# A change to a kernel

A Trainium2 kernel in raw Bass. Each change is traced through the code before it is run; then its result is given, and at the end why.

## The inputs

From the reference program:

~~~python
D_MODEL = 1024
BATCH = 1
SEQ = 512
DEPTH = 1
CHUNK = 64
N_META = 16
Q_BLOCK = 128
EPS = 1e-6
ROPE_THETA = 10000.0
CONV_W = 256
CONV_K = 3
MLA_HEADS = 8
QK_NOPE = 64
QK_ROPE = 32
QK_HEAD = QK_NOPE + QK_ROPE
V_HEAD = 64
MLA_W = MLA_HEADS * V_HEAD
Q_RANK = 256
KV_RANK = 128
RET_HEADS = 4
RET_HEAD = 64
RET_W = RET_HEADS * RET_HEAD
D_MIX = CONV_W + MLA_W + RET_W
IN_SPLITS = (CONV_W, CONV_W, CONV_W, CONV_W, Q_RANK, KV_RANK, QK_ROPE, MLA_W, RET_W, RET_W, RET_W, RET_W)
D_IN = int(np.sum(IN_SPLITS))
IN_OFFSETS = tuple(int(o) for o in np.cumsum(IN_SPLITS)[:-1])
MEM_LEN = 256
GLA_HEADS = 4
GLA_DK = D_MODEL // 8
GLA_DV = D_MODEL // 4
GLA_GATE_RANK = 16
GLA_GATE_TEMP = 16.0
GLA_CHUNK = 64
DSA_HEADS = 8
DSA_KV_HEADS = 2
DSA_HEAD_DIM = 128
IDX_HEADS = 8
IDX_DIM = 64
IDX_TOPK_MAX = 256
MEM_HEADS = 4
MEM_HEAD_DIM = D_MODEL // 4
N_GROUPS = 4
EXPERTS_PER_GROUP = 4
N_EXPERTS = N_GROUPS * EXPERTS_PER_GROUP
EXPERT_TOPK = 2
D_EXPERT = D_MODEL // 4
def setup_inputs(seed=0):
    out = dict(first_inputs(seed))
    for name, value in second_inputs(seed + 1).items():
        if name != "x":
            out[name + "_2"] = value
    return out
def setup_inputs(seed=0):
    import zlib
    import numpy as np
    out = dict(_drawn_inputs(seed))
    spreads = {}
    factors = {'conv_b': 3.946,
     'q_a_norm': 5.877,
     'kv_a_norm': 3.555,
     'q_norm': 8.0,
     'k_norm': 4.273,
     'g_mem_2': 6.32,
     'gla_norm_2': 31.957,
     'dsa_q_norm_2': 28.918,
     'dsa_k_norm_2': 26.239,
     'idx_k_norm_2': 14.692,
     'mem_q_norm_2': 8.0,
     'mem_k_norm_2': 7.805,
     'b_r1_2': 61.921,
     'b_r2_2': 56.877,
     'b_gla_a2_2': 3.387,
     'g_ffn_2': 8.0}
    for name, (base, spread) in spreads.items():
        noise = np.random.default_rng([zlib.crc32(name.encode()), seed]).standard_normal(out[name].shape)
        drawn = base * np.exp(spread * noise) if base else spread * noise
        out[name] = jnp.asarray(drawn.astype(out[name].dtype))
    for name, factor in factors.items():
        out[name] = (out[name] * factor).astype(out[name].dtype)
    return out
~~~

## The kernel

This version passes the check below. Parts that the changes do not touch are left out, as marked.

~~~python
from contextlib import ExitStack
import numpy as np
import concourse.bass as bass
from concourse import mybir
F32 = mybir.dt.float32
F32R = mybir.dt.float32r
ALU = mybir.AluOpType
ACTF = mybir.ActivationFunctionType
X = mybir.AxisListType.X
P = 128
D = 1024
KC = D // P
SEQ = 512
NT = SEQ // P
# ... lines 15 to 18 left out
QKN, QKR, VH = 64, 32, 64
QKH = QKN + QKR
MLA_H = 8
RET_H, RET_D = 4, 64
# ... lines 23 to 28 left out
N_EXP = 16
# ... lines 30 to 32 left out
RAW_SLOTS = 4
# ... lines 34 to 49 left out
        self.count = dict.fromkeys(sections, 0)
        self.section = sections[0]
        self.at = {}
        self.known = known.setdefault(engine, {})
        self.ends = known.setdefault(engine + " ends", {})
    def done(self, *keys):
        self.count[self.section] += 1
        for key in keys:
            assert key not in self.at, key
            self.at[key] = (self.section, self.count[self.section])
        return self.sems[self.section], 1
    def after(self, *key):
        section, value = self.known.get(key, (self.section, 1)) if not self.ends else self.known[key]
        return self.sems[section], value
def weight_items(w):
    items = {}
    def add(name, src, cols, chunks=KC, per=2):
# ... lines 67 to 129 left out
E_UNITS = 6
# ... lines 131 to 134 left out
META_COLS = {"ret_qk": slice(256, 512), "ret_vz": slice(0, 256)}
# ... lines 136 to 152 left out
    pairs, turns = MLA_H // 2, MLA_H // 2 * NT
# ... lines 154 to 163 left out
    order = [("mla_transposes", 0), ("mla_transposes", 1)]
# ... lines 165 to 189 left out
    for i, step in enumerate(these):
# ... lines 191 to 195 left out
def make_order():
    order = [("constants",), ("norm", "h"), ("turn_h", "meta"), ("turn_h", 0), ("turn_h", 1)]
# ... lines 198 to 204 left out
    last = item("w_out1")
# ... lines 206 to 228 left out
    gates, turns = item("gate10"), item("mem_q1")
# ... lines 230 to 243 left out
    tiles = [[("part", "w_out21", u, b) for u in range(KC // 2)] for b in range(NT)]
    order += tiles[0] + tiles[1] + [("ffn_tile", 0)] + tiles[2] + [("router", 0), ("ffn_tile", 1)]
    order += tiles[3][:1] + [("router", 1), ("ffn_tile", 2)] + tiles[3][1:] + [("router", 2), ("ffn_tile", 3), ("router", 3)]
    order += [("route", 0), ("sort",), ("weights", 4), ("perm", 0, 0, 1, 2, 3), ("route", 1)]
    order += [("resort", 0, i) for i in range(4)] + [("combine_s", 0)] + [("permT", 0, j) for j in range(2)]
# ... lines 249 to 270 stand in the diff
    return ["start"] + [step[1] for step in order if step[0] == "section"] + ["overflow"]
NORMS = {"h": "ln_w", "h2": "g_mix_2", "mem": "g_mem_2"}
def program(nc, w, out, known):
    order = make_order()
    items = weight_items(w)
    units, first_unit = [], {}
    for step in order:
# ... lines 278 to 283 left out
    expert_unit = len(units)
    for e in range(N_EXP):
        units += items[f"expert{e}"] + items[f"down{e}0"] + items[f"down{e}1"]
    with ExitStack() as ctx:
        base = 16512
        def sb(name, shape, at_kb, dt=F32):
            assert base + at_kb * 1024 + 4 * int(np.prod(shape[1:])) <= nc.sbuf_usable_end, name
            return nc.alloc_sbuf_tensor_at(name, shape, dt, offset=base + round(at_kb * 32) * 32)
        def semaphore(name):
            return ctx.enter_context(nc.semaphore(name))
        ps = ctx.enter_context(nc.psum_tensor("ps", [P, 8, 512], F32))
# ... lines 295 to 300 left out
        mix_hi = sb("mix_hi", [P, KC, SEQ], 81, F32R)
        mix_lo = sb("mix_lo", [P, KC, SEQ], 97, F32R)
        x1 = sb("x1", [P, NT, D], 113)
        gains = sb("gains", [P, 64], 129)
        ident = sb("ident", [P, P], 129.25)
# ... lines 306 to 311 left out
        SC = 134.5
# ... lines 313 to 412 left out
        m_probT = sb("m_probT", [P, 2, MEM], 116)
        xs_hi = sb("xs_hi", [P, NT, D], SC, F32R)
# ... lines 415 to 422 stand in the diff
        e_silu = sb("e_silu", [P, D_EXP], SC + 66)
# ... lines 424 to 430 stand in the diff
        before_r = sb("before_r", [P, P], SC + 40, F32R)
        ones_r = sb("ones_r", [P, P], SC + 40.5, F32R)
        over = sb("over", [P, NT, N_EXP], SC + 69.125)
        gain_pairs = sb("gain_pairs", [P, KC], SC + 72.9375)
# ... lines 435 to 452 left out
        gain_in = semaphore("gain_in")
        w_landed = [semaphore(f"w_landed{i}") for i in range(RAW_SLOTS)]
# ... lines 455 to 458 left out
        landed, total, raw_last, raw_before = [], [0] * RAW_SLOTS, {}, []
        for g, (_, _, pieces) in enumerate(units):
            total[raw_at(g)] += 16 * len(pieces)
            landed.append(total[raw_at(g)])
# ... lines 463 to 468 stand in the diff
        x_home = semaphore("x_home")
        mask_in = semaphore("mask_in")
        gains_in = [semaphore(f"gains_in{i}") for i in range(2)]
        zeroed = semaphore("zeroed")
        x_in = [semaphore(f"x_in{i}") for i in range(NT + 1)]
# ... lines 474 to 480 stand in the diff
        ACT = Progress(nc, ctx, "scalar", sections, known)
        DVE = Progress(nc, ctx, "vector", sections, known)
# ... lines 483 to 485 left out
        NORM_TILES = {"h": [(x1[:, t, :], xs[:, t, :], P) for t in range(NT)] + [(meta[:, :], metas[:, :], N_META)],
# ... lines 487 to 542 left out
        def paired_rows(k):
            return slice(2 * P * (k // 2) + k % 2, 2 * P * (k // 2) + 2 * P, 2)
# ... lines 545 to 641 left out
        def _(sp):
# ... lines 643 to 646 left out
            for g, (chunks, n, pieces) in enumerate(units):
                if g == 4:
# ... lines 649 to 652 left out
                    sp.dma_start(qk_gain[:, 1, :], w["k_norm"][0].partition_broadcast(P)).then_inc(rope_in, 16)
                if raw_before[g] is not None:
                    sp.wait_ge(*low_by(raw_before[g]).after("w_lo", raw_before[g]))
                if g == first_unit["mem_kv1"] + 2:
                    for t in range(NT):
                        sp.wait_ge(*DVE.after("x", "w_out1", t))
                        sp.dma_start(out[0, P * t:P * (t + 1), :], x1[:, t, :]).then_inc(x_away, 16)
                if g == first_unit["w_out20"]:
                    sp.wait_ge(x_away, 16 * NT)
# ... lines 662 to 667 stand in the diff
                        sp.dma_start(raw_slot(g)[:, a:b], src).then_inc(w_landed[raw_at(g)], 16)
                    else:
                        sp.dma_start(slot[:, :, a:b], src).then_inc(w_landed[raw_at(g)], 16)
            for n in range(2):
                for t in range(NT):
                    sp.wait_ge(*DVE.after("x", N_EXP - 1, t, n))
                    sp.dma_start(out[0, P * t:P * (t + 1), 512 * n:512 * n + 512],
                                 x1[:, t, 512 * n:512 * n + 512]).then_inc(stored, 16)
            sp.wait_ge(stored, 32 * NT)
        @block.gpsimd
        def _(pool):
# ... lines 679 to 708 left out
            for step, *a in order:
# ... lines 710 to 719 left out
                elif step == "small":
                    split_low(min(expert_unit, first_unit[a[0]] + 3))
                elif step == "part" and a[2] == 0:
# ... lines 723 to 728 stand in the diff
                    pool.tensor_tensor(xs_lo[:, t, :], x1[:, t, :], xs_hi[:, t, :].bitcast(F32),
                                       ALU.subtract).then_inc(*POOL.done(("xs_lo", t)))
        n_gain_dmas = len(GAINS) // 2 + 1
        @block.tensor
        def _(pe):
            readers = {b: [] for b in range(8)}
            def claim(bank, *who):
                for engine, key in readers[bank]:
                    pe.wait_ge(*engine.after(*key))
                readers[bank] = list(who)
# ... lines 739 to 742 left out
            def small_item(name):
# ... lines 744 to 763 left out
                for t in range(NT + meta):
                    rows = P if t < NT else N_META
                    tr = pe.transpose(ps[0:rows, 5, n * t:n * t + n], small_t[0:n, P * t:P * t + rows], ident[0:n, 0:n])
# ... lines 767 to 777 left out
            def part(name, u, b):
# ... lines 779 to 789 left out
                if name in META_COLS and b == "meta":
                    claim(4, (DVE, ("meta_add", name, u)))
                    cols = META_COLS[name]
# ... lines 793 to 1076 left out
            def mem_turn(j):
                pe.wait_ge(*DVE.after("m_norm", j))
                claim(5, (ACT, ("m_PT", j)))
                for b in range(2):
                    tr = pe.transpose(ps[:, 5, P * b:P * b + P], m_prob[:, j % 3, P * b:P * b + P], ident[:, :])
# ... lines 1082 to 1093 left out
            def ffn_tile(t):
                pe.wait_ge(*DVE.after("x", "w_out21", t))
                for k in range(KC):
# ... lines 1097 to 1099 left out
                    tr = pe.transpose(ps[:, bank, P * (k % 4):P * (k % 4) + P], x1[:, t, P * k:P * k + P], ident[:, :])
                    if k % 4 == 3:
                        tr.then_inc(*PE.done(("tileT", t, k // 4), *([("tileT", t)] if k == KC - 1 else [])))
            def router(t):
# ... lines 1104 to 1107 left out
                for k in range(KC):
# ... lines 1109 to 1111 left out
                    mm = pe.matmul(ps[:, t, 0:20], act_lo[:, k, rows], router_w[:, k, 0:20], start=False, stop=(k == KC - 1),
                                   skip_group_check=True)
                mm.then_inc(*PE.done(("routed", t)))
            def sort():
# ... lines 1116 to 1118 left out
                pe.matmul(ps[:, 6, 0:N_EXP * NT], before_r[:, :], hot[:, :, :].rearrange("p t n -> p (t n)"), start=True, stop=False,
                          skip_group_check=True)
                for t in range(1, NT):
                    for b in range(t):
                        mm = pe.matmul(ps[:, 6, N_EXP * t:N_EXP * (t + 1)], ones_r[:, :], hot[:, b, :], start=False, stop=(b == t - 1),
                                       skip_group_check=True)
                mm.then_inc(*PE.done(("ranks",)))
            def counts():
                claim(4, (DVE, ("most",)))
                for t in range(NT):
                    mm = pe.matmul(ps[:, 4, 0:N_EXP], ones_r[:, :], hot[:, t, :], start=(t == 0),
                                   stop=(t == NT - 1), skip_group_check=True)
# ... lines 1131 to 1137 stand in the diff
                        if k == 0:
                            pe.wait_ge(*DVE.after("perm", pair, t))
                            pe.wait_ge(*(POOL if t < NT - 1 else DVE).after("xs_lo", t))
                        for x in (xs_hi, xs_lo):
                            mm = pe.matmul(ps[:, bank, cols], x[:, t, paired_rows(k)], perm[:, t, :],
                                           start=(t == 0 and x is xs_hi), stop=(t == NT - 1 and x is xs_lo), skip_group_check=True)
                mm.then_inc(*PE.done(("resorted", pair, i)))
            def combine_sorted(pair):
                pe.wait_ge(*DVE.after("combine_lo"))
                for t in range(NT):
                    pe.wait_ge(*DVE.after("perm", pair, t))
                bank = job_bank["combine_s", pair]
# ... lines 1150 to 1159 stand in the diff
                for t in range(NT):
                    pe.wait_ge(*DVE.after("perm", pair, t))
                    tr = pe.transpose(ps[:, bank, P * t:P * t + P], perm[:, t, P * j:P * j + P].bitcast(F32), ident[:, :])
                tr.then_inc(*PE.done(("perm_turned", pair, j)))
            def up(e):
                g0 = expert_unit + E_UNITS * e
                pair, bank = e // 2, e % 2
# ... lines 1167 to 1173 stand in the diff
                    mm = product(ps[:, bank, :], mix_hi[:, k, at:at + P], mix_lo[:, k, at:at + P], wh, wl, k == 0, k == KC - 1)
                    if k % 2:
                        mm.then_inc(*PE.done(("unit", g0 + k // 2), *([("up", e)] if k == KC - 1 else [])))
            def turn(e):
                pe.wait_ge(*DVE.after("hid", e))
                claim(4, (DVE, ("hid_lo", e)))
                for c in range(2):
                    tr = pe.transpose(ps[:, 4, P * c:P * c + P], hid[:, e % 2, P * c:P * c + P], ident[:, :])
                tr.then_inc(*PE.done(("turn", e)))
            def down(e):
                pe.wait_ge(*DVE.after("hid_lo", e))
                for n in range(2):
# ... lines 1186 to 1192 left out
                    mm.then_inc(*PE.done(("unit", g), ("down", e, n)))
            def unsort(e0, count, t, n):
                bank = job_bank["unsort", e0, count, t, n]
                claim(bank, (DVE, ("x", e0, t, n)))
                for e in range(e0, e0 + count):
                    pe.wait_ge(*ACT.after("permT", e // 2, e % 2))
# ... lines 1199 to 1206 stand in the diff
                with pe.If_ne(active[0], 0):
                    PE.section = "overflow"
# ... lines 1209 to 1220 stand in the diff
                        for t in range(NT):
                            if t == 0:
                                pe.wait_ge(*DVE.after("o_w_lo", e, E_UNITS - 1))
# ... lines 1224 to 1231 left out
                            for c in range(2):
                                tr = pe.transpose(ps[:, 1, P * c:P * c + P], hid[:, 0, P * c:P * c + P], ident[:, :])
# ... lines 1234 to 1255 left out
            def mix_ret():
                for c in range(4, 6):
                    bank = 6 + c % 2
                    claim(bank, (DVE, ("mix_lo", 2 + c)))
                    for t in range(NT):
                        pe.wait_ge(*DVE.after("y_ret", t))
                        tr = pe.transpose(ps[:, bank, P * t:P * t + P], y_ret[:, t, P * (c - 4):P * (c - 3)], ident[:, :])
# ... lines 1263 to 1265 left out
            for step, *a in order:
# ... lines 1267 to 1338 left out
                elif step == "combine_s":
# ... lines 1340 to 1342 left out
                    active = load_flags(pe, "pe")
                elif step == "resort":
# ... lines 1345 to 1350 stand in the diff
                    turn(*a)
                elif step == "down":
                    down(*a)
                elif step == "unsort":
                    unsort(*a)
# ... lines 1356 to 1360 left out
        def _(act):
# ... lines 1362 to 1396 left out
            def norm(name):
# ... lines 1398 to 1404 left out
                for k in range(KC):
                    act.wait_ge(*PE.after("T", name, k))
                    nc.scalar.activation(hi[:, k, off:off + n], ps[:, 4 + k % 4, 0:n], ACTF.Copy,
                                         scale=col(NORMS[name], k)).then_inc(*ACT.done(("hi", name, k)))
# ... lines 1409 to 1426 left out
            def evict(name, b):
# ... lines 1428 to 1462 left out
                elif name.startswith("w_ukv"):
# ... lines 1464 to 1466 left out
                    nc.scalar.activation(dst[:, :, 0:QKN], src[:, :, 0:QKN], ACTF.Copy,
                                         scale=ss[0:rows, 2, NT + b:NT + b + 1]).then_inc(*ACT.done(("k_raw", n, b)))
# ... lines 1469 to 1524 left out
            def resort(pair, i):
                if pair >= 2:
                    act.wait_ge(*PE.after("up", 2 * pair - 3))
                act.wait_ge(gain_in, 16)
                act.wait_ge(*PE.after("resorted", pair, i))
                for k in (2 * i, 2 * i + 1):
# ... lines 1531 to 1536 stand in the diff
                    act.wait_ge(*PE.after("spent", 2 * pair - 3))
                nc.scalar.activation(permT[:, pair % 2, j, :], ps[:, job_bank["permT", pair, j], :],
                                     ACTF.Copy).then_inc(*ACT.done(("permT", pair, j)))
            def up(e):
                act.wait_ge(*PE.after("up", e))
                if e:
                    act.wait_ge(*DVE.after("hid", e - 1))
                act.wait_ge(*DVE.after("combine_s", e // 2))
# ... lines 1545 to 1567 stand in the diff
                        for i in range(E_UNITS):
                            if i == 4:
                                act.wait_ge(*DVE.after("o_w_lo", e, 3))
                            slot = raw[:, i % RAW_SLOTS, :].rearrange("p (k n) -> p k n", k=2)
                            for a, b, src in units[expert_unit + E_UNITS * e + i][2]:
                                if i < 4:
                                    act.dma_start(raw[:, i % RAW_SLOTS, a:b], src).then_inc(over_in, 16)
                                else:
                                    act.dma_start(slot[:, :, a:b], src).then_inc(over_in, 16)
# ... lines 1577 to 1580 left out
                        for t in range(NT):
# ... lines 1582 to 1584 left out
                            nc.scalar.activation(e_silu[:, :], ps[:, 0, 0:D_EXP], ACTF.Silu,
                                                 scale=combine[:, t, N_EXP:N_EXP + 1]).then_inc(*ACT.done(("o_silu", e, t)))
# ... lines 1587 to 1696 left out
            def mem_scores(j):
# ... lines 1698 to 1700 left out
                nc.scalar.activation(m_prob[:, j % 3, :], ps[:, 4, 0:MEM], ACTF.Exp, bias=sm[:, 1, j:j + 1],
                                     scale=q_scale("mem", j), accum_out=sm[:, 2, j:j + 1]).then_inc(*ACT.done(("m_exp", j)))
# ... lines 1703 to 1713 left out
            def mix_mem():
# ... lines 1715 to 1718 left out
            def mem_squares():
# ... lines 1720 to 1743 left out
            def route(part):
# ... lines 1745 to 1750 left out
            def loads(section):
# ... lines 1752 to 1754 left out
                elif section == "experts":
                    act.dma_start(r_bias[:, 0:4], w["b_r1_2"][0].partition_broadcast(P)).then_inc(route_in, 16)
# ... lines 1757 to 1762 stand in the diff
                act.wait_ge(*PE.after("T", "h", KC - 1))
                act.wait_ge(*PE.after("T", "h", "meta"))
# ... lines 1765 to 1817 left out
            def mix_mla():
                act.wait_ge(*DVE.after("y", "mla", MLA_H // 2 - 1))
                act.wait_ge(*PE.after("O", "mla", MLA_H // 2 * NT - 1))
                for c in range(4):
                    nc.scalar.activation(mix_hi[:, 2 + c, :], z_mla[:, c, :], ACTF.Copy).then_inc(*ACT.done(("mix_hi", 2 + c)))
            def mix_ret():
                for c in range(4, 6):
                    act.wait_ge(*PE.after("mixT", 2 + c))
                    nc.scalar.activation(mix_hi[:, 2 + c, :], ps[:, 6 + c % 2, :], ACTF.Copy,
                                         scale=col("ret_norm")).then_inc(*ACT.done(("mix_hi", 2 + c)))
            steps = {"mla_sums": mla_sums, "mla_scores": mla_scores, "mla_turn": mla_turn, "ret_start": ret_start,
                     "ret_values": ret_values, "ret_turn": ret_turn, "ret_norm": ret_norm, "mix_mla": mix_mla, "mix_ret": mix_ret, "gla_low": gla_low, "gla_decays": gla_decays,
                     "gla_turn": gla_turn, "gla_values": gla_values, "mix": mix, "idx_key": idx_key, "idx_norm": idx_norm,
# ... lines 1831 to 1837 stand in the diff
                if step == "part" and a[0].startswith("gate") and a[1] == a[2] == 0:
                    b, n = int(a[0][4]), int(a[0][5])
# ... lines 1840 to 1884 left out
        def _(dve):
# ... lines 1886 to 1927 left out
            def low_part(key, lo, src, hi, gain=1.0):
                return dve.scalar_tensor_tensor(lo, src, gain, hi.bitcast(F32), ALU.mult,
                                                ALU.subtract).then_inc(*DVE.done(key))
# ... lines 1931 to 2242 left out
            def mix_mem():
# ... lines 2244 to 2246 left out
            def route(part):
# ... lines 2248 to 2254 left out
                def one(row):
# ... lines 2256 to 2287 left out
                link(dve.tensor_copy(combine[:, :, N_EXP:N_EXP + 1], ss[:, 2, 0:4].unsqueeze(2)))
                link(dve.tensor_tensor(four(11), four(11), one(9), ALU.mult))
                link(dve.tensor_tensor(four(7), four(7), four(11), ALU.add))
                link(dve.tensor_tensor(four(7), four(7), one(12), ALU.mult))
# ... lines 2292 to 2300 stand in the diff
                dve.tensor_tensor(xs_lo[:, NT - 1, :], x1[:, NT - 1, :], xs_hi[:, NT - 1, :].bitcast(F32),
                                  ALU.subtract).then_inc(*DVE.done(("xs_lo", NT - 1)))
                dve.wait_ge(*PE.after("ranks"))
                dve.wait_ge(*DVE.after("hot"))
                dve.scalar_tensor_tensor(so[:, :, :], ps[:, 6, 0:NT * N_EXP].rearrange("p (t n) -> p t n", n=N_EXP), 1.0,
                                         hot[:, :, :].bitcast(F32),
# ... lines 2307 to 2313 stand in the diff
                    dve.wait_ge(*DVE.after("so"))
                    dve.wait_ge(sort_in, 32)
                for t in tiles:
                    for j in range(2):
                        op = dve.tensor_scalar(perm[:, t, P * j:P * j + P], iota[:, :], so[:, t, 2 * pair + j:2 * pair + j + 1], None,
                                               ALU.is_equal)
                    op.then_inc(*DVE.done(("perm", pair, t)))
            def most_rows():
                dve.wait_ge(*PE.after("counts"))
                dve.tensor_reduce(most[:, 0:1], ps[:, 4, 0:N_EXP], X, ALU.max).then_inc(*DVE.done(("most",)))
# ... lines 2324 to 2327 left out
            def combine_sorted(pair):
                bank = job_bank["combine_s", pair]
# ... lines 2330 to 2348 stand in the diff
                if e >= 2:
                    dve.wait_ge(*PE.after("turn", e - 2))
                dve.tensor_tensor(hid[:, e % 2, :], ps[:, e % 2, D_EXP:2 * D_EXP], e_silu[:, :], ALU.mult).then_inc(*DVE.done(("hid", e)))
            def turn(e):
                dve.wait_ge(*PE.after("turn", e))
                if e >= 2:
                    dve.wait_ge(*PE.after("down", e - 2, 1))
                dve.tensor_copy(hid_hi[:, e % 2, :], ps[:, 4, 0:D_EXP]).then_inc(*DVE.done(("hid_hi", e)))
                dve.wait_ge(*DVE.after("hid_hi", e))
                dve.scalar_tensor_tensor(hid_lo[:, e % 2, :], ps[:, 4, 0:D_EXP], 1.0, hid_hi[:, e % 2, :].bitcast(F32),
                                         ALU.mult, ALU.subtract).then_inc(*DVE.done(("hid_lo", e)))
            def down(e):
# ... lines 2361 to 2368 stand in the diff
                x = x1[:, t, 512 * n:512 * n + 512]
                dve.tensor_tensor(x, ps[:, job_bank["unsort", e0, count, t, n], :], x, ALU.add).then_inc(*DVE.done(("x", e0, t, n)))
            def overflow():
                active = load_flags(dve, "dve")
                with dve.If_ne(active[0], 0):
# ... lines 2374 to 2376 left out
                    dve.tensor_tensor(over[:, :, :], over[:, :, :], combine[:, :, 0:N_EXP], ALU.mult).then_inc(*DVE.done(("o_c",)))
# ... lines 2378 to 2545 left out
            def mix_mla():
                for c in range(4):
                    dve.wait_ge(*ACT.after("mix_hi", 2 + c))
                    low_part(("mix_lo", 2 + c), mix_lo[:, 2 + c, :], z_mla[:, c, :], mix_hi[:, 2 + c, :])
            def mix_ret():
                for c in range(4, 6):
                    dve.wait_ge(*ACT.after("mix_hi", 2 + c))
                    low_part(("mix_lo", 2 + c), mix_lo[:, 2 + c, :], ps[:, 6 + c % 2, :], mix_hi[:, 2 + c, :], col("ret_norm"))
            steps = {"router_weights": router_weights, "ffn_tile": ffn_tile, "router": router, "top_round": top_round, "norm": norm, "norm_scale": norm_scale, "conv": conv, "latent_sums": latent_sums, "mla_sums": mla_sums,
                     "mla_norm": mla_norm, "mla_scores": mla_scores, "mla_turn": mla_turn, "mla_values": mla_values,
                     "ret_scores": ret_scores, "mla_prob": mla_prob, "ret_norm": ret_norm, "mix_mla": mix_mla, "mix_ret": mix_ret, "gla_decays": gla_decays,
# ... lines 2557 to 2563 stand in the diff
            for step, *a in order:
                if step == "constants":
                    dve.memset(ss[:, 0:3, 0:NT + 1], 1.0).then_inc(*DVE.done(("ss0", "h")))
# ... lines 2567 to 2599 left out
def constants():
# ... lines 2601 to 2620 left out
    mm = np.arange(N_META)[:, None]
    decay_m = np.stack([np.exp(g * (c + N_META - mm)) for g in log_g]) * RET_D ** -0.5
    j, i = np.arange(P)[:, None], np.arange(P)[None, :]
    return {
        "c_ident": np.eye(P, dtype=f),
        "c_gla_mask": ((j // CHUNK == i // CHUNK) & (i >= j)).astype(f),
        "c_dsa_mask": np.where(i <= j, 0.0, MASKED).astype(f),
        "c_mla_mask": np.where((np.arange(P)[:, None] < CHUNK) & (np.arange(L)[None, :] >= L - CHUNK), MASKED, 0.0).astype(f),
        "c_rope": rope.astype(f),
        "c_decay": decay.astype(f),
        "c_decay_m": decay_m.astype(f),
        "c_iota": np.arange(SEQ, dtype=f),
        "c_before": (j < i).astype(f),
        "c_scan": np.tile((np.arange(SEQ) % CHUNK != 0).astype(f), (P, 1)),
    }
def kernel(**inputs):
    import concourse.bacc as bacc
    from concourse.bass_utils import run_bass_kernel_spmd
    arrays = {name: np.ascontiguousarray(a) for name, a in inputs.items()}
# ... lines 2640 to 2652 left out
~~~

## The check

Each version is built for the chip and then run in the instruction-level simulator with its race detector on. The run must end, and the outputs must be finite and agree with the reference within bounds. A version can fail by a data race, a semaphore race, a deadlock, NaN or inf, wrong values, a read of memory that it has not written, or a refusal by the build. The simulator fills memory that was never written with NaN and refuses most reads of bytes that still belong to an earlier tile.

## Change 1, to the kernel above

~~~diff
--- before.py
+++ after.py
@@ -249,22 +249,29 @@
     order += [("counts",), ("perm", 1, 0, 1, 2, 3), ("weights", 8)]
     for e in range(N_EXP):
         pair = e // 2
-        gather = [("resort", pair + 1, 0), ("resort", pair + 1, 1), ("combine_s", pair + 1), ("resort", pair + 1, 2), ("resort", pair + 1, 3)]
+        gather = [("combine_s", pair + 1), ("gather", pair + 1)] if pair + 1 < N_EXP // 2 else []
+        rows = [("xturn", pair + 1, j, i) for j in range(2) for i in range(2)]
         turns = [("permT", pair + 1, j) for j in range(2)]
-        if e < 2:
-            jobs = [gather, turns][e]
+        back = [("unsort", e - 2 - e % 2, 2, t, n) for t in ((2, 3) if e % 2 else (0, 1)) for n in range(2)] if e >= 2 else []
+        wanted = [("weights", E_UNITS * e + 9 + i) for i in range(4)]
+        order += [("up", e), wanted[0]] + back[:2] + [wanted[1]] + back[2:]
+        if e == 0:
+            order += gather
+        if e % 2 and pair + 1 < N_EXP // 2:
+            order += rows[:2] + [("turn", e), wanted[2]] + rows[2:] + turns
         elif e == N_EXP - 1:
-            jobs = [("unsort", e - 1, 1, t, n) for n in range(2) for t in range(NT)]
-        elif e % 2:
-            jobs = gather + turns
+            one = [("unsort", e - 1, 1, t, n) for n in range(2) for t in range(NT)]
+            order += one[:3] + [("turn", e), wanted[2]] + one[3:]
         else:
-            jobs = [("unsort", e - 2, 2, t, n) for t in range(NT) for n in range(2)]
-        at = (len(jobs) + 1) // 2
-        wanted = [("weights", E_UNITS * e + 9 + i) for i in range(4)]
-        order += [("up", e), wanted[0]] + jobs[:at - 1] + [wanted[1]] + jobs[at - 1:at] + [("turn", e), wanted[2]]
-        order += jobs[at:] + [wanted[3], ("down", e), ("weights", E_UNITS * e + 14)]
-        if e and e < N_EXP - 3:
-            order += [("perm", (e + 3) // 2, *((0, 1) if e % 2 else (2, 3)))]
+            order += [("turn", e), wanted[2]]
+        if e % 2 == 0 and 2 <= e < N_EXP - 2:
+            order += [("perm", pair + 1, 2, 3)]
+        order += [wanted[3], ("down", e)]
+        if e % 2 == 0 and e:
+            order += gather
+        order += [("weights", E_UNITS * e + 14)]
+        if e % 2 and e < N_EXP - 3:
+            order += [("perm", pair + 2, 0, 1)]
     order += [("overflow",)] + [("unsort", N_EXP - 1, 1, t, n) for n in range(2) for t in range(NT)]
     return order
 def sections_of(order):
@@ -415,8 +422,10 @@
         xs_lo = sb("xs_lo", [P, NT, D], SC + 16, F32R)
         perm = sb("perm", [P, NT, 2 * P], SC + 32, F32R)
         permT = sb("permT", [P, 2, 2, SEQ], SC + 36, F32R)
-        y_hi = sb("y_hi", [P, 2, D], SC + 44, F32R)
-        y_lo = sb("y_lo", [P, 2, D], SC + 52, F32R)
+        y_hi = sb("y_hi", [P, 4, D], SC, F32R)
+        y_lo = sb("y_lo", [P, 4, D], SC + 44, F32R)
+        xg = sb("xg", [P, 2, 2, D], SC + 16)
+        x_over = sb("x_over", [P, NT, D], SC + 16)
         hid_hi = sb("hid_hi", [P, 2, D_EXP], SC + 60, F32R)
         hid_lo = sb("hid_lo", [P, 2, D_EXP], SC + 62, F32R)
         hid = sb("hid", [P, 2, D_EXP], SC + 64)
@@ -424,7 +433,9 @@
         rt = sb("rt", [P, 16, 16], SC + 67)
         combine = sb("combine", [P, NT, N_EXP + 1], SC + 68)
         combine_s = sb("combine_s", [P, 2, 2, N_EXP + 1], SC + 68.3125)
-        combine_r = sb("combine_r", [P, NT, 2, N_EXP + 1], SC + 71.375, F32R)
+        combine_r = sb("combine_r", [P, NT, 2 * (N_EXP + 1) + 1], SC + 71.375, F32R)
+        tokens = sb("tokens", [P, NT], SC + 72.1875)
+        ids = sb("ids", [P, 2, 2], SC + 72.25, mybir.dt.uint32)
         combine_p = sb("combine_p", [P, 2, N_EXP + 1], SC + 72)
         so = sb("so", [P, NT, N_EXP], SC + 68.625)
         hot = sb("hot", [P, NT, N_EXP], SC + 68.875, F32R)
@@ -463,6 +474,9 @@
             raw_before.append(raw_last.get(raw_at(g)))
             raw_last[raw_at(g)] = g
         over_in = semaphore("over_in")
+        spilled = semaphore("spilled")
+        tok_in = semaphore("tok_in")
+        g_in = [semaphore(f"g_in{i}") for i in range(2)]
         const_in = semaphore("const_in")
         mask2_in = semaphore("mask2_in")
         x_away = semaphore("x_away")
@@ -474,7 +488,7 @@
         rope_in = semaphore("rope_in")
         decay_in = semaphore("decay_in")
         stored = semaphore("stored")
-        jobs = [step for step in order if step[0] in ("combine_s", "resort", "permT", "unsort")]
+        jobs = [step for step in order if step[0] in ("combine_s", "resort", "xturn", "permT", "unsort")]
         job_bank = {step: (2, 3, 7)[i % 3] for i, step in enumerate(jobs)}
         sections = sections_of(order)
         PE = Progress(nc, ctx, "tensor", sections, known)
@@ -662,6 +676,10 @@
                     sp.wait_ge(*PE.after("m_O", NT * MEM_H - 1))
                     for t in range(NT):
                         sp.dma_start(x1[:, t, :], out[0, P * t:P * (t + 1), :]).then_inc(x_home, 16)
+                if g == expert_unit + RAW_SLOTS:
+                    for t in range(NT):
+                        sp.wait_ge(*DVE.after("x", "w_out21", t))
+                        sp.dma_start(out[0, P * t:P * (t + 1), :], x1[:, t, :]).then_inc(spilled, 16)
                 slot = raw_slot(g)[:, 0:len(chunks) * n].rearrange("p (k n) -> p k n", n=n)
                 for a, b, src in pieces:
                     if paired(g):
@@ -723,6 +741,17 @@
                     split_low(min(expert_unit, first_unit[a[0]] + (4 if a[0] == "w_out21" else a[1] + 3)))
                 elif step == "weights":
                     split_low(min(len(units), expert_unit + a[0]))
+                elif step == "gather":
+                    pair = a[0]
+                    pool.wait_ge(spilled, 16 * NT)
+                    pool.wait_ge(*DVE.after("ids", pair))
+                    if pair < 3:
+                        pool.wait_ge(*PE.after("resorted", 0, 3))
+                    else:
+                        pool.wait_ge(*PE.after("xturned", pair - 2, 1, 1))
+                    for j in range(2):
+                        pool.indirect_dma_start(xg[:, pair % 2, j, :], None, out[0, :, :],
+                                                bass.IndirectOffsetOnAxis(ids[:, pair % 2, j:j + 1], 0)).then_inc(g_in[pair % 2], 16)
                 elif step == "ffn_tile" and a[0] < NT - 1:
                     t = a[0]
                     pool.wait_ge(*ACT.after("xs_hi", t))
@@ -1131,7 +1160,7 @@
                 mm.then_inc(*PE.done(("counts",)))
             def resort(pair, i):
                 bank = job_bank["resort", pair, i]
-                claim(bank, (DVE, ("s_lo", pair, 2 * i + 1)))
+                claim(bank, (DVE, ("s_lo", 0, 2 * i + 1)))
                 for k in (2 * i, 2 * i + 1):
                     _, cols = pair_half(pair, k)
                     for t in range(NT):
@@ -1150,10 +1179,16 @@
                 claim(bank, (DVE, ("combine_s", pair)))
                 for j in range(2):
                     for t in range(NT):
-                        mm = pe.matmul(ps[:, bank, 2 * (N_EXP + 1) * j:2 * (N_EXP + 1) * (j + 1)], perm[:, t, P * j:P * j + P],
-                                       combine_r[:, t, :, :].rearrange("p h n -> p (h n)"), start=(t == 0), stop=(t == NT - 1),
+                        mm = pe.matmul(ps[:, bank, 36 * j:36 * j + 35], perm[:, t, P * j:P * j + P], combine_r[:, t, :], start=(t == 0), stop=(t == NT - 1),
                                        skip_group_check=True)
                 mm.then_inc(*PE.done(("combined", pair)))
+            def row_turn(pair, j, i):
+                bank = job_bank["xturn", pair, j, i]
+                claim(bank, (DVE, ("s_lo", 2 * pair + j, 4 * i + 3)))
+                pe.wait_ge(g_in[pair % 2], 32 * ((pair + 1) // 2))
+                for k in range(4):
+                    tr = pe.transpose(ps[:, bank, P * k:P * k + P], xg[:, pair % 2, j, paired_rows(4 * i + k)], ident[:, :])
+                tr.then_inc(*PE.done(("xturned", pair, j, i)))
             def perm_turn(pair, j):
                 bank = job_bank["permT", pair, j]
                 claim(bank, (ACT, ("permT", pair, j)))
@@ -1167,7 +1202,7 @@
                 claim(bank, (ACT, ("e_silu", e)), (DVE, ("hid", e)))
                 at = 2 * P * (pair % 2) + P * (e % 2)
                 for k in range(KC):
-                    pe.wait_ge(*DVE.after("s_lo", pair, k))
+                    pe.wait_ge(*DVE.after("s_lo", e, k))
                     if k % 2 == 0:
                         pe.wait_ge(*low_by(g0 + k // 2).after("w_lo", g0 + k // 2))
                     wh, wl = [by_row(x, k) for x in split_slot(g0 + k // 2)]
@@ -1199,8 +1234,8 @@
                     pe.wait_ge(*DVE.after("y_lo", e, n))
                     turned = permT[:, e // 2 % 2, e % 2, P * t:P * t + P]
                     cols = slice(512 * n, 512 * n + 512)
-                    pe.matmul(ps[:, bank, :], turned, y_hi[:, e % 2, cols], start=(e == e0), stop=False)
-                    mm = pe.matmul(ps[:, bank, :], turned, y_lo[:, e % 2, cols], start=False, stop=(e == e0 + count - 1))
+                    pe.matmul(ps[:, bank, :], turned, y_hi[:, e % 4, cols], start=(e == e0), stop=False)
+                    mm = pe.matmul(ps[:, bank, :], turned, y_lo[:, e % 4, cols], start=False, stop=(e == e0 + count - 1))
                 last = t == NT - 1 and n == 1
                 mm.then_inc(*PE.done(("unsorted", e0, t, n), *[("spent", e) for e in range(e0, e0 + count) if last]))
             def overflow():
@@ -1209,12 +1244,10 @@
                     for b in range(8):
                         for engine, key in readers[b]:
                             pe.wait_ge(*engine.after(*key))
+                    pe.wait_ge(over_in, 16 * NT)
                     for k in range(KC):
                         for t in range(NT):
-                            pe.matmul(ps[:, k, P * t:P * t + P], xs_hi[:, t, paired_rows(k)].bitcast(F32), ident[:, :],
-                                      start=True, stop=False, skip_group_check=True)
-                            mm = pe.matmul(ps[:, k, P * t:P * t + P], xs_lo[:, t, paired_rows(k)].bitcast(F32), ident[:, :],
-                                           start=False, stop=True, skip_group_check=True)
+                            mm = pe.transpose(ps[:, k, P * t:P * t + P], x_over[:, t, paired_rows(k)], ident[:, :])
                         mm.then_inc(*PE.done(("o_x", k)))
                     pe.wait_ge(*DVE.after("o_x_lo", KC - 1))
                     for e in range(N_EXP):
@@ -1345,6 +1378,8 @@
                     resort(*a)
                 elif step == "permT":
                     perm_turn(*a)
+                elif step == "xturn":
+                    row_turn(*a)
                 elif step == "up":
                     up(*a)
                 elif step == "turn":
@@ -1531,6 +1566,15 @@
                     to, cols = pair_half(pair, k)
                     nc.scalar.activation(mix_hi[:, k, to], ps[:, job_bank["resort", pair, i], cols], ACTF.Copy,
                                          scale=gain_pairs[:, k:k + 1]).then_inc(*ACT.done(("s_hi", pair, k)))
+            def row_turn(pair, j, i):
+                if pair >= 2:
+                    act.wait_ge(*PE.after("up", 2 * pair - 3))
+                act.wait_ge(gain_in, 16)
+                act.wait_ge(*PE.after("xturned", pair, j, i))
+                at = 2 * P * (pair % 2) + P * j
+                for k in range(4 * i, 4 * i + 4):
+                    nc.scalar.activation(mix_hi[:, k, at:at + P], ps[:, job_bank["xturn", pair, j, i], P * (k % 4):P * (k % 4) + P], ACTF.Copy,
+                                         scale=gain_pairs[:, k:k + 1]).then_inc(*ACT.done(("s_hi", pair, j, k)))
             def perm_turn(pair, j):
                 act.wait_ge(*PE.after("perm_turned", pair, j))
                 if pair >= 2:
@@ -1545,23 +1589,27 @@
                 nc.scalar.activation(e_silu[:, :], ps[:, e % 2, 0:D_EXP], ACTF.Silu,
                                      scale=combine_s[:, e // 2 % 2, e % 2, N_EXP:N_EXP + 1]).then_inc(*ACT.done(("e_silu", e)))
             def down(e):
-                if e >= 2:
-                    act.wait_ge(*PE.after("spent", e - 2))
+                if e >= 4:
+                    act.wait_ge(*PE.after("spent", e - 4))
                 for n in range(2):
                     act.wait_ge(*PE.after("down", e, n))
-                    nc.scalar.activation(y_hi[:, e % 2, 512 * n:512 * n + 512], ps[:, 5 + n, :], ACTF.Copy,
+                    nc.scalar.activation(y_hi[:, e % 4, 512 * n:512 * n + 512], ps[:, 5 + n, :], ACTF.Copy,
                                          scale=combine_s[:, e // 2 % 2, e % 2, e:e + 1]).then_inc(*ACT.done(("y_hi", e, n)))
             def overflow():
                 active = load_flags(act, "act")
                 with act.If_ne(active[0], 0):
                     ACT.section = "overflow"
+                    act.wait_ge(spilled, 16 * NT)
+                    act.wait_ge(*PE.after("down", N_EXP - 1, 1))
+                    for t in range(NT):
+                        act.dma_start(x_over[:, t, :], out[0, P * t:P * (t + 1), :]).then_inc(over_in, 16)
                     for k in range(KC):
                         act.wait_ge(*PE.after("o_x", k))
                         nc.scalar.activation(mix_hi[:, k, :], ps[:, k, :], ACTF.Copy,
                                              scale=gain_pairs[:, k:k + 1]).then_inc(*ACT.done(("o_x_hi", k)))
                     for g in range(len(units) - RAW_SLOTS, len(units)):
                         act.wait_ge(*low_by(g).after("w_lo", g))
-                    landed_over = 0
+                    landed_over = 16 * NT
                     for e in range(N_EXP):
                         if e:
                             act.wait_ge(*DVE.after("o_y", e - 1, NT - 1))
@@ -1757,6 +1805,7 @@
                     act.dma_start(r_bias[:, 4:20], w["b_r2_2"][0].partition_broadcast(P)).then_inc(route_in, 16)
                     act.dma_start(iota[:, :], w["c_iota"][1:P + 1].partition_broadcast(P)).then_inc(sort_in, 16)
                     act.dma_start(before_t[:, :], w["c_before"]).then_inc(sort_in, 16)
+                    act.dma_start(tokens[:, :], w["c_iota"].rearrange("(t p) -> p t", p=P)).then_inc(tok_in, 16)
                     act.dma_start(gain_pairs[:, :].rearrange("p (b k) -> p b k", k=2),
                                   w["g_ffn_2"][0].rearrange("(b p k) -> p b k", p=P, k=2)).then_inc(gain_in, 16)
             def mla_sums():
@@ -1831,7 +1880,7 @@
                      "idx_scores": idx_scores, "dsa_prepare": dsa_prepare, "dsa_scale": dsa_scale, "dsa_scores": dsa_scores,
                      "dsa_turn": dsa_turn, "dsa_values": dsa_values, "mix_dsa": mix_dsa, "mix_mem": mix_mem, "mem_squares": mem_squares, "mem_load": mem_load, "mem_prepare": mem_prepare, "mem_scale": mem_scale,
                      "mem_scores": mem_scores, "mem_turn": mem_turn, "mem_values": mem_values, "route": route,
-                     "resort": resort, "permT": perm_turn, "up": up, "down": down, "overflow": overflow}
+                     "resort": resort, "xturn": row_turn, "permT": perm_turn, "up": up, "down": down, "overflow": overflow}
             act.wait_ge(zeroed, 2)
             load_gains(act, 1)
             for step, *a in order:
@@ -2292,9 +2341,11 @@
                 dve.tensor_tensor(c4, hot_g, four(7).unsqueeze(3).to_broadcast([P, NT, 4, 4]),
                                   ALU.mult).then_inc(*DVE.done(("combine",)))
                 dve.wait_ge(*DVE.after("combine"))
-                dve.tensor_copy(combine_r[:, :, 0, :], combine[:, :, :]).then_inc(*DVE.done(("combine_hi",)))
+                dve.wait_ge(tok_in, 16)
+                dve.tensor_copy(combine_r[:, :, 34:35], tokens[:, :].unsqueeze(2)).then_inc(*DVE.done(("token_r",)))
+                dve.tensor_copy(combine_r[:, :, 0:17], combine[:, :, :]).then_inc(*DVE.done(("combine_hi",)))
                 dve.wait_ge(*DVE.after("combine_hi"))
-                dve.tensor_tensor(combine_r[:, :, 1, :], combine[:, :, :], combine_r[:, :, 0, :].bitcast(F32),
+                dve.tensor_tensor(combine_r[:, :, 17:34], combine[:, :, :], combine_r[:, :, 0:17].bitcast(F32),
                                   ALU.subtract).then_inc(*DVE.done(("combine_lo",)))
             def sort():
                 dve.wait_ge(*ACT.after("xs_hi", NT - 1))
@@ -2307,7 +2358,7 @@
                                          ALU.add, ALU.mult).then_inc(*DVE.done(("so",)))
             def one_hot(pair, *tiles):
                 if pair:
-                    dve.wait_ge(*PE.after("resorted", pair - 1, 3))
+                    dve.wait_ge(*PE.after("resorted", 0, 3))
                     dve.wait_ge(*PE.after("combined", pair - 1))
                     dve.wait_ge(*PE.after("perm_turned", pair - 1, 1))
                 else:
@@ -2330,19 +2381,31 @@
                 dve.wait_ge(*PE.after("combined", pair))
                 if pair >= 2:
                     dve.wait_ge(*ACT.after("y_hi", 2 * pair - 3, 1))
-                both = ps[:, bank, 0:4 * (N_EXP + 1)].rearrange("p (j h n) -> p h j n", j=2, h=2)
+                both = ps[:, bank, 0:72].rearrange("p (j m) -> p j m", j=2)
+                if pair >= 3:
+                    dve.wait_ge(g_in[pair % 2], 32 * ((pair - 1) // 2))
+                dve.tensor_copy(ids[:, pair % 2, :].unsqueeze(2), both[:, :, 34:35]).then_inc(*DVE.done(("ids", pair)))
                 if pair:
                     dve.wait_ge(*DVE.after("combine_s", pair - 1))
-                dve.tensor_copy(combine_p[:, :, :], both[:, 1, :, :]).then_inc(*DVE.done(("combine_p", pair)))
+                dve.tensor_copy(combine_p[:, :, :], both[:, :, 17:34]).then_inc(*DVE.done(("combine_p", pair)))
                 dve.wait_ge(*DVE.after("combine_p", pair))
-                dve.tensor_tensor(combine_s[:, pair % 2, :, :], both[:, 0, :, :], combine_p[:, :, :],
+                dve.tensor_tensor(combine_s[:, pair % 2, :, :], both[:, :, 0:17], combine_p[:, :, :],
                                   ALU.add).then_inc(*DVE.done(("combine_s", pair)))
             def resort(pair, i):
                 dve.wait_ge(*ACT.after("s_hi", pair, 2 * i + 1))
                 dve.wait_ge(gain_in, 16)
                 for k in (2 * i, 2 * i + 1):
                     to, cols = pair_half(pair, k)
-                    low_part(("s_lo", pair, k), mix_lo[:, k, to], ps[:, job_bank["resort", pair, i], cols], mix_hi[:, k, to],
+                    dve.scalar_tensor_tensor(mix_lo[:, k, to], ps[:, job_bank["resort", pair, i], cols], gain_pairs[:, k:k + 1],
+                                             mix_hi[:, k, to].bitcast(F32), ALU.mult,
+                                             ALU.subtract).then_inc(*DVE.done(("s_lo", 0, k), ("s_lo", 1, k)))
+            def row_turn(pair, j, i):
+                dve.wait_ge(*ACT.after("s_hi", pair, j, 4 * i + 3))
+                dve.wait_ge(gain_in, 16)
+                at = 2 * P * (pair % 2) + P * j
+                for k in range(4 * i, 4 * i + 4):
+                    low_part(("s_lo", 2 * pair + j, k), mix_lo[:, k, at:at + P],
+                             ps[:, job_bank["xturn", pair, j, i], P * (k % 4):P * (k % 4) + P], mix_hi[:, k, at:at + P],
                              gain_pairs[:, k:k + 1])
             def up(e):
                 dve.wait_ge(*ACT.after("e_silu", e))
@@ -2361,8 +2424,8 @@
                 for n in range(2):
                     cols = slice(512 * n, 512 * n + 512)
                     dve.wait_ge(*ACT.after("y_hi", e, n))
-                    dve.scalar_tensor_tensor(y_lo[:, e % 2, cols], ps[:, 5 + n, :], combine_s[:, e // 2 % 2, e % 2, e:e + 1],
-                                             y_hi[:, e % 2, cols].bitcast(F32), ALU.mult,
+                    dve.scalar_tensor_tensor(y_lo[:, e % 4, cols], ps[:, 5 + n, :], combine_s[:, e // 2 % 2, e % 2, e:e + 1],
+                                             y_hi[:, e % 4, cols].bitcast(F32), ALU.mult,
                                              ALU.subtract).then_inc(*DVE.done(("y_lo", e, n)))
             def unsort(e0, count, t, n):
                 dve.wait_ge(*PE.after("unsorted", e0, t, n))
@@ -2557,7 +2620,7 @@
                      "gla_turn": gla_turn, "gla_states": gla_states, "gla_rstd": gla_rstd, "mix": mix, "idx_norm": idx_norm,
                      "idx_scores": idx_scores, "dsa_scale": dsa_scale, "dsa_scores": dsa_scores,
                      "mix_dsa": mix_dsa, "mem_scale": mem_scale, "mem_scores": mem_scores,
-                     "mix_mem": mix_mem, "mem_squares": mem_squares, "route": route, "sort": sort, "perm": one_hot, "resort": resort, "up": up, "turn": turn, "down": down,
+                     "mix_mem": mix_mem, "mem_squares": mem_squares, "route": route, "sort": sort, "perm": one_hot, "resort": resort, "xturn": row_turn, "up": up, "turn": turn, "down": down,
                      "unsort": unsort, "overflow": overflow}
             fill = [expert_unit]
             mem_fill = [first_unit["mem_kv0"]]
~~~

### Trace

1. The diff, hunk by hunk.
- Order: `resort` survives for pair 0 only; pairs 1 to 7 use `combine_s`, `gather`, four `xturn`, two `permT`; `unsort` blocks move.
- Tiles: `y_hi` [P,4,D] at SC, `y_lo` at SC+44, `xg` and `x_over` at SC+16, `combine_r` 35 wide, `tokens`, `ids`.
- Semaphores: `spilled`, `tok_in`, `g_in[0..1]`. `xturn` joins the bank rotation 2, 3, 7.
- SP spills `x1` into `out` at unit expert_unit+4. Pool gathers rows by `ids`.
- PE: new claim key, 35-column `combined`, `row_turn`, `s_lo` per expert, `y_*[e % 4]`, overflow transposes `x_over`.
- ACT: `row_turn`, `spent` e-4, overflow load, `tokens` load. DVE: token column, `ids`, `row_turn`, waits of `one_hot`.

2. Order by hand.
- e=0: up 0, combine_s 1, gather 1, turn 0, down 0.
- e=1: up 1, xturn(1,0,0), xturn(1,0,1), turn 1, xturn(1,1,0), xturn(1,1,1), permT 1, down 1, perm(2,0,1).
- e=2: up 2, unsort(0,2) tiles 0 and 1, turn 2, perm(2,2,3), down 2, combine_s 2, gather 2.
- e=3: up 3, unsort(0,2) tiles 2 and 3, xturn 2, permT 2.
- e=11 gives perm(7,0,1), e=12 perm(7,2,3) and gather 7, e=13 xturn 7. At e=14 `gather` is empty. e=15 does unsort(12) tiles 2 and 3, then unsort(14,1).
Every pair from 1 to 7 has four perm tiles, one combine_s and four `xturn`.

3. Does `y_hi` over `xs_hi` (both SC to SC+16) destroy live rows? The last readers of `xs_hi` are PE's pair 0 resorts, and Pool and DVE while making `xs_lo`; PE waits for the latter before its matmuls. ACT writes `y_hi` 0 after `PE.after("down", 0, n)`, later in PE's order, and matmuls complete in order. The overflow no longer reads `xs_hi`. Closed.

4. `xg` is 2·2·1024·4 = 16 KiB at SC+16 to SC+32, over `xs_lo`. Gathers 1 and 2 wait for `resorted 0,3`. Gather 3 rewrites half 1 and waits for `xturned 1,1,1`; gather 7 waits for `xturned 5,1,1`. `perm` begins at SC+32. `y_lo` spans SC+44 to SC+60, where `hid_hi` begins; `permT` ends at SC+44. These fit.

5. Semaphore counts. Each gather adds 32 to one parity. PE waits `32 * ((pair + 1) // 2)`: pair 1 32, pair 2 32, pair 3 64, pair 4 64, pair 7 128, which equals the totals issued on that parity. DVE, before rewriting `ids`, waits `32 * ((pair - 1) // 2)`: pair 3 32, pair 4 32, pair 7 96, the previous gather of that parity. The next gather of a parity is issued only after the new `ids`, and after the older rows were turned, so no other increment can satisfy a wait early. The Trainium skill (DMA: Bandwidth & Descriptors) says two DMAs sharing a semaphore can fill an intermediate count; here only the full sum of both is awaited.

6. Can `x1` change while the spill reads it? The first `x1` update is DVE unsort(0,2,0,0), after PE `unsorted`. PE issued that after xturn 1, which waited `g_in[1]` for 32; Pool had issued that gather after `spilled` reached 64. The chain is complete. The spill itself waits for all four `("x", "w_out21", t)`. Final stores to `out` wait for the last expert's `x`, after gather 7 was consumed.

7. Are the row numbers right? `tokens` is `c_iota` viewed `(t p) -> p t`, so 128t+p, from 0, matching `out` rows. One-hot `perm` picks one of at most 511, a 9-bit integer, and DVE converts from PSUM to uint32. An unused slot gives 0: row 0, a legal address, with all combine columns 0, so its silu scale and output scale are 0. Column 34 is written before `combine_lo`, which PE awaits; `tok_in` 16 precedes the copy.

8. Layout of `combined`: outputs at 0:35 and 36:71 of one bank. DVE views 0:72 as two of 36, taking 0:17 high, 17:34 low, 34:35 token; column 35 of neither half is read. The second group's start clears bits, not data, and the first group is complete by then. The 35-column F32R operand is odd in width, and the Trainium skill does not say that this is refused.

9. Placement: `combine_r` is 4·35·4 = 560 B from 71.375, ending at 71.922. `combine_p` is 136 B from 72, ending at 72.133. `tokens` 16 B at 72.1875, `ids` 16 B at 72.25, `gain_pairs` at 72.9375. No printed tile collides. Lines 435 to 452 are left out. `tokens` loads with a strided innermost dimension; the Trainium skill calls that one descriptor per element, slow rather than wrong.

10. `row_turn`: transposing a [128 slots, 128 stride-2 features] slice gives features by slots, the layout `paired_rows` gave. Four of 128 fp32 columns fill one 2 KiB bank. ACT writes `mix_hi` at 256·(pair%2)+128·j after `up(2·pair-3)`, the last reader of that half. DVE starts after `s_hi` 4i+3, so the two do not meet on the bank. Keys are s_lo 2..15 from turns, and 0 and 1 from the pair 0 resort through the double `done`.

11. y slots and `permT`. down 4 waits for `spent 0`, recorded by unsort(0,2,3,1) at e=3. down 15 waits for `spent 11`, recorded at e=13. permT 2 waits for `spent 1`, also earlier in e=3. No cycle.

12. `combine_s` 2 rewrites slot 0 at the end of e=2, after `y_hi` (1,1), while pair 1 uses slot 1. `perm` 2 waits for `combined 1` and `perm_turned 1,1`, its last readers; dropping the later `resorted` wait removes no reader.

13. Could Pool block the weights? Gather 1 follows weights 10 and needs the spill, which SP does before loading unit 4; SP needs `w_lo` of unit 0 and the four `("x", "w_out21", t)`. Gather 2 needs PE's down 2, whose units are split by weights 24. Both advance.

14. Overflow: ACT waits for `spilled` 64 and PE `down` 15, loads `x_over`, adding 64 to `over_in`. PE waits for 64 before the transposes, and `landed_over` starts at 64. Later loads follow PE's `o_x` marks through ACT's order, so the count stays clean.

15. Forecast: the riskiest new access is the gather from `out` into `xg`, closed by `pool.wait_ge(spilled, 16 * NT)`, the `ids` wait and the `xturned` wait. The remaining doubts are the odd F32R width and the unprinted neighbours of `tokens`; no printed line makes either fail. A pass is expected.

Verdict before the run: it passes the check (chance of passing: 74 in 100).

### Result

The version was refused by the build.

~~~text
ValueError: Your last dimension for in_c_iota ap.ap=[[1, 128], [128, 4]] isn't contiguous! This results in O(n) DMAs for 1 element each. Fix or silence with `dma_start(..., allow_slow_non_contiguous=True)` or `with nc.allow_non_contiguous_dma(reason=...)`, which add [1, 1] padding
  line 2709, in build: program(nc, w, out, known)
  line 1395, in program: @block.scalar
  line 1932, in _: loads(a[0])
  line 1808, in loads: act.dma_start(tokens[:, :], w["c_iota"].rearrange("(t p) -> p t", p=P)).then_inc(tok_in, 16)
~~~

## Trying a fix

Step 9 called the `tokens` load one descriptor per element, slow rather than wrong. The build refuses exactly that: `in_c_iota` arrives as `[[1, 128], [128, 4]]`, whose last dimension has step 128 and count 4. The row numbers need a source without that DMA; `before_r` supplies one.

~~~diff
--- before.py
+++ after.py
@@ -476,5 +476,4 @@
         over_in = semaphore("over_in")
         spilled = semaphore("spilled")
-        tok_in = semaphore("tok_in")
         g_in = [semaphore(f"g_in{i}") for i in range(2)]
         const_in = semaphore("const_in")
@@ -1806,5 +1805,4 @@
                     act.dma_start(iota[:, :], w["c_iota"][1:P + 1].partition_broadcast(P)).then_inc(sort_in, 16)
                     act.dma_start(before_t[:, :], w["c_before"]).then_inc(sort_in, 16)
-                    act.dma_start(tokens[:, :], w["c_iota"].rearrange("(t p) -> p t", p=P)).then_inc(tok_in, 16)
                     act.dma_start(gain_pairs[:, :].rearrange("p (b k) -> p b k", k=2),
                                   w["g_ffn_2"][0].rearrange("(b p k) -> p b k", p=P, k=2)).then_inc(gain_in, 16)
@@ -2342,6 +2340,8 @@
                                   ALU.mult).then_inc(*DVE.done(("combine",)))
                 dve.wait_ge(*DVE.after("combine"))
-                dve.wait_ge(tok_in, 16)
-                dve.tensor_copy(combine_r[:, :, 34:35], tokens[:, :].unsqueeze(2)).then_inc(*DVE.done(("token_r",)))
+                dve.wait_ge(*DVE.after("rows_after"))
+                for t in range(NT):
+                    op = dve.tensor_scalar(combine_r[:, t, 34:35], tokens[:, 0:1], -1.0, float(P * t + P - 1), ALU.mult, ALU.add)
+                op.then_inc(*DVE.done(("token_r",)))
                 dve.tensor_copy(combine_r[:, :, 0:17], combine[:, :, :]).then_inc(*DVE.done(("combine_hi",)))
                 dve.wait_ge(*DVE.after("combine_hi"))
@@ -2353,4 +2353,5 @@
                                   ALU.subtract).then_inc(*DVE.done(("xs_lo", NT - 1)))
                 dve.wait_ge(*PE.after("ranks"))
+                dve.tensor_reduce(tokens[:, 0:1], before_r[:, :].bitcast(F32), X, ALU.add).then_inc(*DVE.done(("rows_after",)))
                 dve.wait_ge(*DVE.after("hot"))
                 dve.scalar_tensor_tensor(so[:, :, :], ps[:, 6, 0:NT * N_EXP].rearrange("p (t n) -> p t n", n=N_EXP), 1.0,
~~~

Row p of `before_r` holds 127 - p ones, so 128t + 127 minus that sum is exactly 128t + p, and no DMA remains to refuse. The wait for `ranks` puts the sum after the writer of `before_r`; `permT` overwrites it only after `perm`. The combine block likely runs in route 1, after sort. The main risk is a second fault hidden so far: the 35-column F32R operand of `combined`, or an unprinted neighbour of `tokens`. Chance of passing: 60 in 100.

The patched version was refused by the build.

~~~text
DOES NOT COMPILE: (Matmult: I-7923)Source Kernel "build:"File "kernel.py",line 1181 [INTERNAL_ERROR] [NCC_IXCG864] ISA check failed
 6# 0x0000561B980C559B in bin/walrus_driver
[cut]
~~~

### A second try, on top of the first

The first fault is gone: the program now builds, and a second one that it hid shows in the back end. `NCC_IXCG864` is a failed ISA check on a Matmult at line 1181, likely the `combined` product; the list is cut. Change 1 replaced its 34-column F32R operand with `combine_r[:, t, :]`, 2·17 + 1 = 35 columns. Every printed F32R product besides it has an even width: 16, 20, 64, 128, 512. The odd width also starts `combine_r` tiles 1 and 3 at odd elements 35 and 105. Step 8 saw the oddness and let it pass. A repair can make width and row pitch even: 36 fits the existing 36-column pitch of `ps`. Column 35 must be written as well, since the matmul reads it; a second copy of the row number does that.

~~~diff
--- before.py
+++ after.py
@@ -434,5 +434,5 @@
         combine = sb("combine", [P, NT, N_EXP + 1], SC + 68)
         combine_s = sb("combine_s", [P, 2, 2, N_EXP + 1], SC + 68.3125)
-        combine_r = sb("combine_r", [P, NT, 2 * (N_EXP + 1) + 1], SC + 71.375, F32R)
+        combine_r = sb("combine_r", [P, NT, 2 * (N_EXP + 1) + 2], SC + 71.375, F32R)
         tokens = sb("tokens", [P, NT], SC + 72.1875)
         ids = sb("ids", [P, 2, 2], SC + 72.25, mybir.dt.uint32)
@@ -1179,5 +1179,5 @@
                 for j in range(2):
                     for t in range(NT):
-                        mm = pe.matmul(ps[:, bank, 36 * j:36 * j + 35], perm[:, t, P * j:P * j + P], combine_r[:, t, :], start=(t == 0), stop=(t == NT - 1),
+                        mm = pe.matmul(ps[:, bank, 36 * j:36 * j + 36], perm[:, t, P * j:P * j + P], combine_r[:, t, :], start=(t == 0), stop=(t == NT - 1),
                                        skip_group_check=True)
                 mm.then_inc(*PE.done(("combined", pair)))
@@ -2342,5 +2342,6 @@
                 dve.wait_ge(*DVE.after("rows_after"))
                 for t in range(NT):
-                    op = dve.tensor_scalar(combine_r[:, t, 34:35], tokens[:, 0:1], -1.0, float(P * t + P - 1), ALU.mult, ALU.add)
+                    for c in (34, 35):
+                        op = dve.tensor_scalar(combine_r[:, t, c:c + 1], tokens[:, 0:1], -1.0, float(P * t + P - 1), ALU.mult, ALU.add)
                 op.then_inc(*DVE.done(("token_r",)))
                 dve.tensor_copy(combine_r[:, :, 0:17], combine[:, :, :]).then_inc(*DVE.done(("combine_hi",)))
~~~

Width 36 and row starts 0, 36, 72 and 108 are all even, and the outputs 0:36 and 36:72 fill just the columns DVE views. `combine_r` takes 4·36·4 = 576 bytes and ends at 71.9375, before `combine_p` at 72. All 36 columns are written before `combine_lo`. What stays open is the gather, the uint32 conversion and the unprinted neighbours, none of which has yet run in the simulator. Chance of passing: 66 in 100.

The patched version passed the check.

The pass shows that the patch cures both faults for the check; it was not run on a chip. It keeps the gather, at the price of one reduction, eight small Vector writes and an unused column. The second try's "the program now builds" holds only for the Python builder; the back end still refused the first patch. That `before_r` is a copy of `c_before`, that PE waits for its writer before the `ranks` products, and that route 1 computes `combine`, rested on left-out lines. The list "16, 20, 64, 128, 512" is wrong: `resort` streams `perm[:, t, :]`, 256 columns, and no printed F32R product streams 128.

## Why change 1 failed

Two build rules decide the case. The first comes from the builder's own message: a DMA with a last dimension that is not contiguous is refused unless the call or its context allows it. The Trainium skill (DMA: Bandwidth & Descriptors) gives such a pattern's cost and advises against it. Before the change there was no `tokens` load.

The second is the back end's ISA check on the Matmult. Its message names no field. The run bears out only that a 35-column F32R operand with a row pitch of 35 is refused and that 36 for both is accepted; operand width, output width, pitch and start offset were not tested apart. Removing one line above it puts the `mm` of `combine_sorted` at the reported line. Before the change the operand had 2·17 = 34 columns and rows that began at even elements.

On a chip. The build refuses this version, so no program exists and nothing reaches a chip.

The trace in hindsight. Step 9 reached the load and dropped it: "the Trainium skill calls that one descriptor per element, slow rather than wrong." It assumed that a costly pattern is an accepted one, and never wrote out the steps and counts. The adjacent load of `gain_pairs` shows the contrast: `"(b p k) -> p b k"` with `k=2` keeps step 1 in its last dimension.

Step 8 noticed the odd width and let it stand, though nothing that it cited allowed it. Step 15 kept that doubt but left out the load's access pattern, and its forecast of a pass was false. Its "no printed line makes either fail" is false too: the printed `mm` of `combine_sorted` is the product that the back end refused. The first run could not settle the width, because the build stopped at the load; the second run refused that product. Step 9's byte counts, 560 and 136, hold when recounted.

To carry over. When a change adds a `dma_start` over a rearranged DRAM tensor, write out the step and count of each dimension. A last dimension with a step above 1 and a count above 1 is a build refusal here unless the call or its context allows it, and not merely a slow load. When a change makes the width or row pitch of an F32R matmul operand odd, suspect the ISA check. Padding both to even was accepted here, though the runs do not tell whether both are required. Write any padding that the matmul reads.
